# A change to a kernel

A Trainium2 kernel in raw Bass. Each change is traced through the code before it is run; then its result is given, and at the end why.

## The inputs

From the reference program:

~~~python
D_MODEL = 1024
BATCH = 1
SEQ = 512
DEPTH = 1
N_MIXERS = 2
RMS_EPS = 1e-6
MLA_HEADS = 8
QK_NOPE_DIM = 128
QK_ROPE_DIM = 64
V_HEAD_DIM = 128
Q_LORA_RANK = 384
KV_LORA_RANK = 256
ROPE_THETA = 10000.0
Q_BLOCK = 128
MLA_WIDTH = MLA_HEADS * V_HEAD_DIM
MLA_QK_DIM = QK_NOPE_DIM + QK_ROPE_DIM
MLA_IN_WIDTH = Q_LORA_RANK + KV_LORA_RANK + QK_ROPE_DIM + MLA_WIDTH
HYENA_WIDTH = D_MODEL
HYENA_ORDER = 2
SHORT_CONV = 3
POS_EMB_DIM = 33
POS_BANDS = (POS_EMB_DIM - 1) // 2
FILTER_HIDDEN = 64
N_DIRS = 2
DECAY_TARGET = 1e-2
FAST_DECAY_PCT = 0.3
SLOW_DECAY_PCT = 1.5
MIN_DECAY = math.log(DECAY_TARGET) / SLOW_DECAY_PCT
MAX_DECAY = math.log(DECAY_TARGET) / FAST_DECAY_PCT
FILTER_OUT_GAIN = 0.05
HYENA_IN_WIDTH = (HYENA_ORDER + 1) * HYENA_WIDTH + HYENA_WIDTH
GLA_HEADS = 4
GLA_DK = D_MODEL // 2
GLA_DV = D_MODEL
GLA_GATE_RANK = 16
GLA_TAU = 16.0
GLA_CHUNK = 64
DSA_HEADS = 8
DSA_HEAD_DIM = 128
DSA_LATENT = 256
IDX_HEADS = 8
IDX_DIM = 64
DSA_TOPK = 256
def setup_inputs(seed=0):
    out = dict(first_inputs(seed))
    for name, value in second_inputs(seed + 1).items():
        if name != "x":
            out[name + "_2"] = value
    return out
def setup_inputs(seed=0):
    import zlib
    import numpy as np
    out = dict(_drawn_inputs(seed))
    spreads = {}
    factors = {'l0_norm': 8.0,
     'l0_q_norm': 8.0,
     'l0_kv_norm': 8.0,
     'final_norm': 10.643,
     'gla_w_gate_up_2': 3.104,
     'gla_b_gate_2': 8.0,
     'gla_norm_g_2': 19.182,
     'dsa_kv_norm_g_2': 4.52,
     'norm2_g_2': 8.96}
    for name, (base, spread) in spreads.items():
        noise = np.random.default_rng([zlib.crc32(name.encode()), seed]).standard_normal(out[name].shape)
        drawn = base * np.exp(spread * noise) if base else spread * noise
        out[name] = __import__('jax').numpy.asarray(drawn.astype(out[name].dtype))
    for name, factor in factors.items():
        out[name] = (out[name] * factor).astype(out[name].dtype)
    return out
~~~

## The kernel

This version passes the check below. Parts that the changes do not touch are left out, as marked.

~~~python
from contextlib import ExitStack
import numpy as np
import concourse.bass as bass
from concourse import mybir
F32 = mybir.dt.float32
F32R = mybir.dt.float32r
U32 = mybir.dt.uint32
ALU = mybir.AluOpType
ACT = mybir.ActivationFunctionType
AXX = mybir.AxisListType.X
P = 128
T = 512
NT = 4
EPS = 1e-6
ITEM = 2048
H = 8
# ... lines 17 to 23 stand in the diff
LN = 16448
GLA_STEPS = [("project", 0), ("project", 1), ("mix", 0), ("project", 2), ("mix", 1), ("project", 3), ("mix", 2),
# ... lines 26 to 47 left out
IT = {}
for _i, (_name, _k, _) in enumerate(PLAN):
# ... lines 50 to 52 left out
class Sig:
    def __init__(self, sem, by=1):
        self.sem, self.by, self.n, self.at, self.counting = sem, by, 0, {}, True
    def begin(self):
        self.n, self.counting = 0, False
    def of(self, step):
        self.n += self.by
        if self.counting:
            assert step not in self.at, step
            self.at[step] = self.n
        assert self.at[step] == self.n, step
        return self.sem
    def __getitem__(self, step):
        return self.sem, self.at.get(step, 1) if self.counting else self.at[step]
    def all(self):
        return self.sem, max(self.at.values(), default=0)
# ... lines 69 to 71 left out
    def wait_ge(self, *steps):
        for sem, value in steps:
            if self.passed.get(sem.name, 0) < value:
                self.passed[sem.name] = value
                self.engine.wait_ge(sem, value)
class Counted:
    def then_inc(self, sem, by=1):
        return self
    def matmul(self, *args, **kwargs):
        return self
    def wait_ge(self, *args):
        return self
# ... lines 84 to 88 left out
        self.free, self.of = free, {}
    def fill(self, q, step):
        b, emptied = self.free.pop(0)
        self.of[step] = b
        for sig, name in emptied:
            q.wait_ge(sig[name])
        return b
    def give(self, step, *emptied):
        self.free.append((self.of[step], emptied))
class Local:
    def __init__(self, L, at=0):
        self.L, self.at = L, at
    def __call__(self, n):
        ap = self.L[:, self.at:self.at + n]
        self.at += n
        assert self.at <= LN, self.at
        return ap
def F(ap):
    return ap.bitcast(F32)
def mul(e, o, a, b, start, stop=False):
    return e.matmul(o, a, b, start=start, stop=stop, skip_group_check=True)
def mul3(e, o, a, b, start, stop=False):
    mul(e, o, a[0], b[0], start)
    mul(e, o, a[0], b[1], False)
    return mul(e, o, a[1], b[0], False, stop)
class Parts:
    def __init__(self, base, n, first=0):
        self.base, self.n, self.first = base, n, first
# ... lines 117 to 119 left out
def build(nc, ins, out):
    ctx = ExitStack()
    with ctx:
        def sb(name, n, dt=F32):
            return ctx.enter_context(nc.sbuf_tensor(name, [P, n], dt))
        sigs = []
        def sig(name, by=1):
            sigs.append(Sig(ctx.enter_context(nc.semaphore(name)), by))
            return sigs[-1]
# ... lines 129 to 135 stand in the diff
        ada = sb("ada", 48)
# ... lines 137 to 149 stand in the diff
        def V(name, j):
            o, _ = VEC[name]
# ... lines 152 to 156 left out
        ident, ones, iota = C("ident"), C("ones"), C("iota")
# ... lines 158 to 160 left out
        X, Y = Parts(xhl, 4096), Parts(yhl, 4096)
        CQ, CK = Parts(yhl, 2560), Parts(yhl, 2560, 3)
# ... lines 163 to 171 left out
        put_gates = [sig(f"put_gates{i}", 16) for i in range(2)]
        put_hidden = [sig(f"put_hidden{i}", 16) for i in range(2)]
        put_out = sig("put_out", 16)
        act_hi, dve_lo = sig("act_hi"), sig("dve_lo")
# ... lines 176 to 179 left out
        pe_sel, act_sel, dve_sel, pool_sel = (sig(n) for n in ("pe_sel", "act_sel", "dve_sel", "pool_sel"))
        pe_dsa, act_dsa, dve_dsa, pool_dsa = (sig(n) for n in ("pe_dsa", "act_dsa", "dve_dsa", "pool_dsa"))
# ... lines 182 to 187 stand in the diff
            r, n = i % NR, PLAN[i][2]
            return raw[:, r * ITEM:r * ITEM + n]
# ... lines 190 to 223 left out
        def chunk(i, c, width=256):
            hi, lo = hi_lo(i)
            def at(k):
                o = k * width + c * P
                return hi[:, o:o + P], lo[:, o:o + P]
            return at
        def project(e, q, b, i, c, src, ready, nk=8, width=256):
            q.wait_ge(act_hi[i, 1], dve_lo[i, 1])
            return mm3(e, q, b, chunk(i, c, width), src, ready, nk)
# ... lines 233 to 247 left out
        def copy(e, dst, src):
            return e.activation(dst, src, ACT.Copy)
        loc = Local(L)
        cq, ckv, kpe, gate = loc(1536), loc(1024), loc(T), loc(4096)
# ... lines 252 to 255 left out
        R = l0_dg
# ... lines 257 to 360 left out
        def vector_l0(e, q):
            q.wait_ge(in_vec["vec"])
            for k in range(8):
# ... lines 364 to 368 left out
                hi, lo = X(k)
# ... lines 370 to 373 left out
            for ch in range(15):
# ... lines 375 to 389 left out
                        e.tensor_tensor(latent(j), b, R, ALU.mult).then_inc(dve_l0.of(("leave", j)))
                    elif j == 5:
                        e.tensor_tensor(kpe, b, cosT, ALU.mult).then_inc(dve_l0.of(("leave", j)))
                    elif j == 6:
                        e.tensor_tensor(l0_pet, b, sinT, ALU.mult).then_inc(dve_l0.of(("leave", j)))
# ... lines 395 to 406 left out
                if ch == 8:
# ... lines 408 to 422 left out
                    for j in range(5):
                        hi, lo = CQ(j)
# ... lines 425 to 434 left out
        loc = Local(L)
# ... lines 436 to 456 left out
        def tensor_mla(e, q):
            def head(hd):
# ... lines 459 to 471 left out
                if j == 1:
                    spent[iq] = pe_mla, ("q", hd)
                    hi, lo = hi_lo(ikv)
# ... lines 475 to 485 left out
            def scores(hd):
                j = hd % 2
                rows = slice(64 * j, 64 * j + 64)
# ... lines 489 to 535 left out
        def scalar_mla(e, q):
# ... lines 537 to 549 left out
            def soften(hd):
                for qt in range(NT):
# ... lines 552 to 555 left out
                    e.activation(mla_p[qt][hd % 2], mla_banks.of["s", hd, qt], ACT.Exp, bias=st[:, 1:2], scale=mla_scale,
                                 accum_out=st[:, 2:3]).then_inc(act_mla.of(("exp", hd, qt)))
# ... lines 558 to 576 left out
        def vector_mla(e, q):
# ... lines 578 to 617 left out
            def finish(hd):
# ... lines 619 to 623 left out
                hi, lo = Y0(hd)
# ... lines 625 to 642 left out
        loc = Local(L)
        out_dg, out_tmp = loc(T), loc(4 * T)
        out_sum = [loc(T), loc(T)]
        out_part = [out_tmp[:, i * T:(i + 1) * T] for i in range(4)]
# ... lines 647 to 697 left out
        def modulate_act(e, q, act, dve, shift, x_spent):
            for k in range(9):
                if k < 8:
                    t = out_part[k % 4]
                    q.wait_ge(dve["gain", k], dve["mod"])
                    e.activation(t, t, ACT.Identity, bias=AD(shift, k), scale=mod[:, k:k + 1]
                                 ).then_inc(act.of(("shifted", k)))
                if k >= 1:
                    q.wait_ge(act["shifted", k - 1], x_spent)
                    copy(e, X(k - 1)[0], out_part[(k - 1) % 4]).then_inc(act.of(("x", k - 1)))
        def modulate_dve(e, q, act, dve, R):
            for k in range(10):
                if k < 8:
                    if k >= 4:
                        q.wait_ge(act["x", k - 4], dve["x", k - 4])
                    e.tensor_tensor(out_part[k % 4], xt(k), R, ALU.mult).then_inc(dve.of(("gain", k)))
                if k >= 2:
                    hi, lo = X(k - 2)
                    q.wait_ge(act["x", k - 2])
                    e.tensor_tensor(lo, out_part[(k - 2) % 4], F(hi), ALU.subtract).then_inc(dve.of(("x", k - 2)))
        def vector_out(e, q):
            q.wait_ge(pe_mla.all(), act_mla.all())
# ... lines 720 to 757 left out
        loc = Local(L)
# ... lines 759 to 764 left out
        S = [loc(256) for _ in range(7)]
# ... lines 766 to 773 left out
        def tensor_gla(e, q):
# ... lines 775 to 786 left out
            def first(h):
# ... lines 788 to 798 left out
                hi, lo = hi_lo(i)
# ... lines 800 to 809 left out
            def mix(h):
# ... lines 811 to 831 left out
                for c in range(7):
                    o = 256 * (c // 2 % 2)
                    rows = slice(64 * (c % 2), 64 * (c % 2) + 64)
# ... lines 835 to 869 left out
        def scalar_gla(e, q):
# ... lines 871 to 876 left out
            e.activation(iw.rearrange("p (t h) -> p t h", t=4),
                         gla_banks.of["iw"][:, 0:P].rearrange("p (t h) -> p t h", t=4)[:, :, 16:24], ACT.Copy,
                         scale=8.0 ** -0.5).then_inc(act_gla.of("iw"))
            def first(h):
# ... lines 881 to 897 left out
            def mix(h):
# ... lines 899 to 905 left out
                bv = gla_banks.of["at", h].rearrange("p (t q) -> p t q", t=4)
# ... lines 907 to 932 left out
        def vector_gla(e, q):
            split_lo(e, q, 21)
            q.wait_ge(in_rel["rel"])
            def first(h):
# ... lines 937 to 1008 left out
        loc = Local(L, keep)
# ... lines 1010 to 1014 left out
        loc = Local(L, keep + 1024)
# ... lines 1016 to 1155 left out
        loc = Local(L, keep2)
# ... lines 1157 to 1308 left out
        def vector_dsa(e, q):
# ... lines 1310 to 1332 left out
            def finish(hd):
                hi, lo = Y(hd)
# ... lines 1335 to 1375 left out
        loc = Local(L, keep)
# ... lines 1377 to 1381 left out
        def xe_ready(k):
            return act_mix["x", k], dve_mix["x", k]
# ... lines 1384 to 1432 left out
        def vector_mix(e, q):
# ... lines 1434 to 1436 left out
            for m in range(8):
# ... lines 1438 to 1441 left out
                e.tensor_tensor(g, mix_banks.of["bb", m], g, ALU.mult).then_inc(dve_mix.of(("bb", m)))
                q.wait_ge(dve_mix["bb", m])
                e.tensor_tensor(y, y, g, ALU.add).then_inc(dve_mix.of(("ym sum", m)))
                hi, lo = X(m)
# ... lines 1446 to 1448 left out
            for m in range(8):
# ... lines 1450 to 1452 left out
                e.scalar_tensor_tensor(xt(m), mix_banks.of["out", m], AD(2, m), xt(m), ALU.mult, ALU.add
                                       ).then_inc(dve_mix.of(("x3", m)))
            e.scalar_tensor_tensor(mod[:, 0:8], ada[:, 32:40], 1.0, n_vec["norm2_g_2"], ALU.add, ALU.mult
                                   ).then_inc(dve_mix.of("mod"))
            q.wait_ge(pe_mix["sum"])
            e.tensor_scalar(stat_a[:, 0:4], mix_banks.of["sum"][:, 0:4], 1.0 / 1024, EPS, ALU.mult, ALU.add
                            ).then_inc(dve_mix.of("mean"))
            q.wait_ge(act_mix["root"])
            e.reciprocal(stat_a[:, 0:4], stat_a[:, 0:4]).then_inc(dve_mix.of("recip"))
            q.wait_ge(dve_mix["recip"])
            diagonals(e, stat_a, 0, out_dg, dve_mix, "diagonal")
            q.wait_ge(pe_mix["R"])
            modulate_dve(e, q, act_mix, dve_mix, mix_banks.of["R"])
        def pool_mix_sums(e, q):
            q.wait_ge(pe_dsa.all(), dve_dsa.all())
# ... lines 1468 to 1488 stand in the diff
            for n, (x, top, at, left) in enumerate(rows):
                q.wait_ge(done[name, n, "top 8"])
# ... lines 1491 to 1506 left out
        def tensor_pq(e, q):
            for h in range(9):
                if h < 8:
# ... lines 1510 to 1516 stand in the diff
                    p = pq_q[(h - 1) % 2]
                    q.wait_ge(in_keys["keys"])
                    for c in range(2):
                        b = pq_banks.fill(q, ("s", h - 1, c))
                        q.wait_ge(act_pq["q", h - 1, c])
                        for qt in range(NT):
                            m = mul(e, b[:, qt * P:(qt + 1) * P], p[:, c * T + qt * P:c * T + (qt + 1) * P],
                                    skT[:, c * P:(c + 1) * P], qt == 0)
# ... lines 1525 to 1531 stand in the diff
                    for c in range(2):
                        q.wait_ge(pe_pq["q", h, c])
                        if h >= 2:
                            q.wait_ge(pe_pq["s", h - 2, 1])
                        copy(e, pq_q[h % 2][:, c * T:(c + 1) * T], pq_banks.of["q", h, c]).then_inc(act_pq.of(("q", h, c)))
# ... lines 1537 to 1543 left out
        def vector_pq(e, q):
            q.wait_ge(act_mix.all())
            for h in range(9):
                if h < 8:
                    split_lo(e, q, IT["w_pq", h] + 1)
                if h > 0:
                    for c in range(2):
                        q.wait_ge(act_pq["s", h - 1, c])
                        for t0 in (0, 2):
                            if h < 8 or c + t0 == 0:
                                pick_keys(e, q, dve_pq, h - 1, c, t0)
# ... lines 1555 to 1607 stand in the diff
                pick_keys(e, q, dve_u, 7, c, t0)
                yield
            q.wait_ge(dve_u[("keys", 7, 1, 2), 1, "at 16"])
            e.tensor_copy(i16, i16.bitcast(U32)).then_inc(dve_u.of("i16"))
            q.wait_ge(dve_u["i16"])
# ... lines 1613 to 1621 stand in the diff
                                        v16v[:, 1, qt, h, :].unsqueeze(1).broadcast_to([P, 16, 16]), ALU.add
                                        ).then_inc(dve_u.of(("pairs", qt, h)))
                    yield
                    q.wait_ge(dve_u["pairs", qt, h0 + 1])
# ... lines 1626 to 1629 left out
                q.wait_ge(dve_u[("pairs", qt, 6), 1, "at 16"])
                e.tensor_scalar(hi16.bitcast(U32), cidx.bitcast(U32), 4, None, ALU.logical_shift_right
                                ).then_inc(dve_u.of(("row", qt)))
# ... lines 1633 to 1638 stand in the diff
                        hs = slice(64 * half, 64 * half + 64)
                        q.wait_ge(dve_u[name, qt, "place"])
                        if half or s:
                            q.wait_ge(dve_u[(name, qt, "half") if half else ("first", qt)])
                        e.tensor_tensor(bg3, fi[:, hs].unsqueeze(2).broadcast_to([P, 64, 16]),
                                        iota[:, 0:16].unsqueeze(1).broadcast_to([P, 64, 16]), ALU.is_equal
                                        ).then_inc(dve_u.of((name, qt, half, "equal")))
                        q.wait_ge(dve_u[name, qt, half, "equal"])
# ... lines 1647 to 1661 stand in the diff
                                ).then_inc(dve_u.of(("best", qt)))
                yield
                yield
                q.wait_ge(act_u["exp", qt])
# ... lines 1666 to 1694 stand in the diff
                load_raw(e, q, 85 + 2 * g)
            load_group(e, q, 2)
        def tensor_u(e, q):
            chosen = pe_select(e, q)
            for g in range(NG):
# ... lines 1700 to 1702 left out
                for n in range(4):
                    i, bb = IT["U", 2 * g + n // 2], n % 2
                    b = u_banks.fill(q, ("h", g, n))
# ... lines 1706 to 1712 stand in the diff
                    u_banks.give(("h", g, n), (act_u, ("h", g, n)))
                    if bb:
# ... lines 1715 to 1717 left out
        def scalar_u(e, q):
            chosen, v = act_select(e, q), act_gated(e, q, 0)
            q.wait_ge(dve_pq[("keys", 6, 1, 2), 1, "at 16"], pe_pq.all())
            for g in range(NG):
                if g == NG - 2:
                    for _ in chosen:
                        pass
                for n in range(4):
# ... lines 1726 to 1736 stand in the diff
                    if g == NG - 1:
# ... lines 1738 to 1744 stand in the diff
                    for _ in chosen:
                        pass
                for n in range(4):
                    i, bb = IT["U", 2 * g + n // 2], n % 2
                    if bb == 0:
                        split_lo(e, q, i + 1)
# ... lines 1751 to 1762 stand in the diff
            if g >= RING:
                q.wait_ge(act_v["a", g - RING, 3], dve_v["a", g - RING, 3])
            q.wait_ge(put_hidden[g % 2][g])
# ... lines 1766 to 1783 stand in the diff
            hv = h.rearrange("p (b c t) -> p b c t", b=4, t=CT)
            gv = g_ring[g % RING].rearrange("p (c b t) -> p b c t", b=4, t=CT)
            for n in range(4):
# ... lines 1787 to 1793 stand in the diff
            for g in range(NG):
                for i in (IT["V", 2 * g] + 4, IT["V", 2 * g] + 5):
# ... lines 1796 to 1802 left out
            q.wait_ge(put_out.all(), put_gates[0].all(), put_gates[1].all(), put_hidden[0].all(), put_hidden[1].all())
        def tensor_v(e, q):
            y = [v_banks.fill(q, ("y", m)) for m in range(8)]
            for g in range(NG):
                for m in range(8):
                    i = IT["V", 2 * g + m // 4]
                    hi, lo = hi_lo(i)
# ... lines 1810 to 1820 stand in the diff
            square_sums(e, q, b, 0, v_sum, True)
            q.wait_ge(act_v["square", 7])
            square_sums(e, q, b, 0, v_sq[0], False).then_inc(pe_v.of("sum"))
# ... lines 1824 to 1832 left out
        def scalar_v(e, q):
            for g in range(NG):
                v = act_gated(e, q, g + 1) if g + 1 < NG else iter(())
                for m in range(8):
# ... lines 1837 to 1839 left out
                    if g == NG - 1:
# ... lines 1841 to 1843 left out
                        e.activation(v_sq[(m - 1) % 2] if m else v_sum, xt(m), ACT.Square).then_inc(act_v.of(("square", m)))
                    next(v, None)
            q.wait_ge(dve_v["mean"])
            e.activation(stat_a[:, 0:4], stat_a[:, 0:4], ACT.Sqrt).then_inc(act_v.of("root"))
            q.wait_ge(dve_v["recip"], dve_lo[len(PLAN) - 1, 1])
            for qt in range(NT):
# ... lines 1850 to 1864 stand in the diff
                        e.tensor_scalar(xt(m), xt(m), V("final_norm_g_2", m), None, ALU.mult
                                        ).then_inc(dve_v.of(("last gain", m)))
                    next(v, None)
            q.wait_ge(pe_v["sum"])
            e.tensor_scalar(stat_a[:, 0:4], v_banks.of["sum"][:, 0:4], 1.0 / 1024, EPS, ALU.mult, ALU.add
                            ).then_inc(dve_v.of("mean"))
            q.wait_ge(act_v["root"])
            e.reciprocal(stat_a[:, 0:4], stat_a[:, 0:4]).then_inc(dve_v.of("recip"))
            q.wait_ge(dve_v["recip"], act_hi[len(PLAN) - 1, 1])
            for qt in range(NT):
                q.wait_ge(pe_v["out", qt, 1])
                e.tensor_scalar(yo[:, qt * 1024 + 512:(qt + 1) * 1024], v_banks.of["out", qt, 1], stat_a[:, qt:qt + 1], None,
                                ALU.mult).then_inc(dve_v.of(("out", qt)))
# ... lines 1878 to 1905 left out
        def vector_program(e):
# ... lines 1907 to 1910 left out
            vector_gla(e, q)
            vector_sel(e, q)
# ... lines 1913 to 1920 stand in the diff
            pool_out_sums(e, q)
            pool_gla_masks(e, q)
# ... lines 1923 to 1928 stand in the diff
            sync_l0(e, q)
            sync_mla(e, q)
# ... lines 1931 to 1955 left out
            gpsimd_program(e)
        @block.sync
# ... lines 1958 to 1964 stand in the diff
        w = np.concatenate([w[:, c] for c in chunks], axis=1)
        n = w.shape[1] // 256
# ... lines 1967 to 2004 left out
    gq, gk, gv, gr, glow, dq, dkv, iq, ik, iw, za, zb = (
# ... lines 2006 to 2008 left out
    ch = []
# ... lines 2010 to 2013 left out
    for name, at, n in (("w_za", za, 1024), ("w_zb", zb, 1024), ("w_dkv", dkv, 256), ("w_iq", iq, 512),
                        ("w_dq", dq, 1024)):
# ... lines 2016 to 2020 left out
    r["w_ukuv"] = np.concatenate([uk, uv], axis=-1).transpose(0, 2, 1, 3).reshape(8, P, 512)
    r["gate_up"] = a["gla_w_gate_up_2"][0]
# ... lines 2023 to 2028 stand in the diff
    from concourse.bass_utils import run_bass_kernel_spmd as run
    nc = bacc.Bacc("TRN2", target_bir_lowering=False, num_devices=1)
# ... lines 2031 to 2036 left out
~~~

## The check

Each version is built for the chip and then run in the instruction-level simulator with its race detector on. The run must end, and the outputs must be finite and agree with the reference within bounds. A version can fail by a data race, a semaphore race, a deadlock, NaN or inf, wrong values, a read of memory that it has not written, or a refusal by the build. The simulator fills memory that was never written with NaN and refuses most reads of bytes that still belong to an earlier tile.

## Change 1, to the kernel above

~~~diff
--- before.py
+++ after.py
@@ -17,7 +17,11 @@
 NEG = -1e30
 FILL = -1e38
 TAKEN = -3e38
-CT = 16
+ND = 3
+TD = ND * P
+BLOCKS = (3, 0, 1, 2)
+RROW = 4
+CT = 32
 NR = 3
 NG = 32
 RING = 3
@@ -129,7 +133,6 @@
         raw = sb("raw", NR * ITEM)
         whl = sb("whl", 4 * ITEM, F32R)
         xhl = sb("xhl", 8192, F32R)
-        yhl = sb("yhl", 8192, F32R)
         XT = sb("XT", 4096)
         cst = sb("cst", NCONST)
         vec = sb("vec", NVEC)
@@ -137,13 +140,15 @@
         mod = sb("mod", 16)
         stat = sb("stat", 32)
         skT = sb("skT", 256)
-        L = sb("L", LN)
+        low = ctx.enter_context(ExitStack())
+        yhl = low.enter_context(nc.sbuf_tensor("yhl", [P, 8192], F32R))
+        L = low.enter_context(nc.sbuf_tensor("L", [P, LN], F32))
         psum = [ctx.enter_context(nc.psum_tensor(f"bank{i}", [P, 512], F32))[:, :] for i in range(8)]
         free = [(b, ()) for b in psum]
         l0_banks, mla_banks, out_banks, gla_banks, sel_banks = (Banks(free) for _ in range(5))
         dsa_banks, mix_banks, pq_banks, u_banks, v_banks = (Banks(free) for _ in range(5))
-        gates = nc.dram_tensor("gates", (T // CT, P, P * CT), F32).ap()
-        hidden = nc.dram_tensor("hidden", (NG, P, 2048), F32).ap()
+        gates = nc.dram_tensor("gates", (TD // CT, P, P * CT), F32).ap()
+        hidden = nc.dram_tensor("hidden", (NG, P, 4 * TD), F32).ap()
         def C(name):
             o, n = CONST[name]
             return cst[:, o:o + n]
@@ -182,6 +187,8 @@
         pe_mix, act_mix, dve_mix, pool_mix = (sig(n) for n in ("pe_mix", "act_mix", "dve_mix", "pool_mix"))
         pe_pq, act_pq, dve_pq = (sig(n) for n in ("pe_pq", "act_pq", "dve_pq"))
         pe_u, act_u, dve_u = (sig(n) for n in ("pe_u", "act_u", "dve_u"))
+        in_row = [sig(f"in_row{i}", 16) for i in range(RROW)]
+        dve_row = sig("dve_row")
         pe_v, act_v, dve_v, pool_v = (sig(n) for n in ("pe_v", "act_v", "dve_v", "pool_v"))
         spent = {}
         def raw_at(i):
@@ -1468,21 +1475,27 @@
             for m in range(1, 7):
                 q.wait_ge(act_mix["square", m], pool_mix["sum", m - 1] if m > 1 else act_mix["square", 0])
                 e.tensor_tensor(mix_sum, mix_sum, mix_sq[(m - 1) % 3], ALU.add).then_inc(pool_mix.of(("sum", m)))
-        loc = Local(L)
-        iaT, ibT, gT = loc(T), loc(T), loc(T)
-        room = loc(2048)
+        low.close()
+        h_tok, y_tok = sb("h_tok", 1024)[:, :], sb("y_tok", 1024)[:, :]
+        row_at, row_gate, row_a = sb("row_at", P, U32)[:, :], sb("row_gate", P)[:, :], sb("row_a", P)[:, :]
+        row = [sb(f"row{i}", 1024)[:, :] for i in range(RROW)]
+        h_both = sb("h_both", 2 * 4 * TD)
+        h_stage = [h_both[:, 0:4 * TD], h_both[:, 4 * TD:8 * TD]]
+        choice = ctx.enter_context(ExitStack())
+        def ch_sb(name, n, dt=F32):
+            return choice.enter_context(nc.sbuf_tensor(name, [P, n], dt))[:, :]
+        iabT, gT = ch_sb("iabT", 2 * TD).rearrange("p (s t) -> p s t", s=2), ch_sb("gT", TD)
+        room = ch_sb("room", 2048)
         cand, big = room[:, 0:1024], room[:, 1024:2048]
-        wk = loc(256)
-        v16, i16 = loc(2 * 4 * P), loc(2 * 4 * P)
-        best, cidx, hi16, lo16, fi, fg = (loc(P) for _ in range(6))
-        tot = loc(16)
+        wk, v16, i16 = ch_sb("wk", 256), ch_sb("v16", 2 * 4 * P), ch_sb("i16", 2 * 4 * P)
+        best, cidx, hi16, lo16, fi, fg, f_row = (ch_sb(n, P) for n in ("best", "cidx", "hi16", "lo16", "fi", "fg", "f_row"))
+        tot = ch_sb("tot", 16)
         v16v = v16.rearrange("p (s t h k) -> p s t h k", s=2, t=4, h=8)
         i16v = i16.rearrange("p (s t h k) -> p s t h k", s=2, t=4, h=8)
-        oh_a, oh_b = [loc(P) for _ in range(6)], [loc(P) for _ in range(6)]
-        h_stage = [loc(2048) for _ in range(2)]
-        g_stage = [loc(P * CT) for _ in range(2)]
-        pq_q = [h_stage[0][:, 0:1024], room[:, 0:1024]]
-        pq_s = [h_stage[0][:, 1024:2048], room[:, 1024:2048]]
+        one_hot = [room[:, n * 1024:(n + 1) * 1024].rearrange("p (s j b) -> p s j b", s=2, j=4) for n in range(2)]
+        g_stage = [ch_sb(f"g_stage{n}", P * CT) for n in range(2)]
+        pq_q = [h_both[:, 0:1024], room[:, 0:1024]]
+        pq_s = [h_both[:, 1024:2048], room[:, 1024:2048]]
         def pick16(e, q, done, name, rows):
             for n, (x, top, at, left) in enumerate(rows):
                 e.max(top[:, 0:8], x).then_inc(done.of((name, n, "top 8")))
@@ -1510,7 +1523,19 @@
                     i = IT["w_pq", h]
                     for c in range(2):
                         b = pq_banks.fill(q, ("q", h, c))
-                        project(e, q, b, i, c, X, xe_ready).then_inc(pe_pq.of(("q", h, c)))
+                        if h + c == 0:
+                            flat = [pq_banks.fill(q, ("h", n)) for n in range(2)]
+                            q.wait_ge(act_hi[i, 1], dve_lo[i, 1])
+                            for k in range(8):
+                                q.wait_ge(*xe_ready(k))
+                                m = mul3(e, b, chunk(i, c)(k), X(k), k == 0, k == 7)
+                                e.transpose(flat[k // 4][:, k % 4 * P:(k % 4 + 1) * P], out_part[k % 4][:, TD:T], ident
+                                            ).then_inc(pe_pq.of(("h", k)))
+                            for n in range(2):
+                                pq_banks.give(("h", n), (act_pq, ("h", n)))
+                        else:
+                            m = project(e, q, b, i, c, X, xe_ready)
+                        m.then_inc(pe_pq.of(("q", h, c)))
                         pq_banks.give(("q", h, c), (act_pq, ("q", h, c)))
                     spent[i] = pe_pq, ("q", h, 1)
                 if h > 0:
@@ -1525,7 +1550,9 @@
                         m.then_inc(pe_pq.of(("s", h - 1, c)))
                         pq_banks.give(("s", h - 1, c), (act_pq, ("s", h - 1, c)))
         def scalar_pq(e, q):
-            q.wait_ge(dve_mix.all(), pool_mix.all())
+            q.wait_ge(dve_mix.all(), pool_mix.all(), pe_pq["h", 7])
+            for n in range(2):
+                copy(e, h_tok[:, n * T:(n + 1) * T], pq_banks.of["h", n]).then_inc(act_pq.of(("h", n)))
             for h in range(9):
                 if h < 8:
                     split_hi(e, q, IT["w_pq", h] + 1)
@@ -1555,53 +1582,71 @@
         def pe_select(e, q):
             for _ in range(3):
                 yield
-            for qt in range(NT):
+            for qt in BLOCKS:
                 for _ in range(8):
                     yield
                 for name in ("first", "second", "gate"):
                     for _ in range(5 if name == "gate" else 4):
                         yield
-                    b = u_banks.fill(q, (name, qt))
-                    q.wait_ge(dve_u[name, qt])
-                    e.transpose(b[:, 0:P], fg, ident).then_inc(pe_u.of((name, qt)))
-                    u_banks.give((name, qt), (act_u, (name, qt)))
+                    if qt < ND:
+                        b = u_banks.fill(q, (name, qt))
+                        q.wait_ge(dve_u[name, qt])
+                        e.transpose(b[:, 0:P], fg, ident).then_inc(pe_u.of((name, qt)))
+                        u_banks.give((name, qt), (act_u, (name, qt)))
                 yield
-                for t0 in range(qt * P, (qt + 1) * P, 4):
+                if qt < ND:
                     yield
-                    b = u_banks.fill(q, ("gates", t0))
-                    for j in range(4):
-                        t = t0 + j
-                        q.wait_ge(dve_u["one-hot", t])
-                        mul(e, b[:, j * P:(j + 1) * P], oh_a[t % 6], oh_b[t % 6], j == 0).then_inc(pe_u.of(("one-hot", t)))
-                    u_banks.give(("gates", t0), (act_u, ("gates", t0)))
+                    for t0 in range(qt * P, (qt + 1) * P, 4):
+                        yield
+                        b = u_banks.fill(q, ("gates", t0))
+                        q.wait_ge(act_u["one-hot", t0])
+                        for j in range(4):
+                            oh = one_hot[t0 // 4 % 2]
+                            m = mul(e, b[:, j * P:(j + 1) * P], oh[:, 0, j], oh[:, 1, j], j == 0)
+                        m.then_inc(pe_u.of(("one-hot", t0)))
+                        u_banks.give(("gates", t0), (act_u, ("gates", t0)))
         def act_select(e, q):
+            def leave(t0):
+                ch, at = t0 // CT, t0 % CT
+                stage = g_stage[ch % 2]
+                q.wait_ge(pe_u["one-hot", t0])
+                if ch >= 2:
+                    q.wait_ge(put_gates[ch % 2][ch - 2])
+                copy(e, stage.rearrange("p (b t) -> p b t", t=CT)[:, :, at:at + 4],
+                     u_banks.of["gates", t0].rearrange("p (t b) -> p b t", t=4)).then_inc(act_u.of(("gates", t0)))
+                if at == CT - 4:
+                    q.wait_ge(act_u["gates", t0])
+                    e.dma_start(gates[ch], stage).then_inc(put_gates[ch % 2].of(ch), 16)
             for _ in range(3):
                 yield
-            for qt in range(NT):
+            for qt in BLOCKS:
                 for _ in range(8):
                     yield
-                for name, dst in (("first", iaT), ("second", ibT), ("gate", gT)):
+                for name in ("first", "second", "gate"):
                     if name == "gate":
                         yield
                         q.wait_ge(dve_u["best", qt])
                         e.activation(fi, best, ACT.Exp).then_inc(act_u.of(("exp", qt)))
                     for _ in range(4):
                         yield
-                    q.wait_ge(pe_u[name, qt])
-                    copy(e, dst[:, qt * P:(qt + 1) * P], u_banks.of[name, qt][:, 0:P]).then_inc(act_u.of((name, qt)))
+                    if qt < ND:
+                        s = slice(qt * P, (qt + 1) * P)
+                        q.wait_ge(pe_u[name, qt])
+                        copy(e, gT[:, s] if name == "gate" else iabT[:, 0 if name == "first" else 1, s],
+                             u_banks.of[name, qt][:, 0:P]).then_inc(act_u.of((name, qt)))
                 yield
-                for t0 in range(qt * P, (qt + 1) * P, 4):
-                    ch, at = t0 // CT, t0 % CT
-                    stage = g_stage[ch % 2]
+                if qt < ND:
+                    for t0 in range(qt * P, (qt + 1) * P, 4):
+                        yield
+                        oh = one_hot[t0 // 4 % 2]
+                        q.wait_ge(dve_u["one-hot", t0])
+                        for j in range(4):
+                            m = e.activation(oh[:, 1, j], oh[:, 1, j], ACT.Copy, scale=gT[:, t0 + j:t0 + j + 1])
+                        m.then_inc(act_u.of(("one-hot", t0)))
+                        if t0 > qt * P:
+                            leave(t0 - 4)
                     yield
-                    q.wait_ge(pe_u["one-hot", t0 + 3])
-                    if ch >= 2:
-                        q.wait_ge(put_gates[ch % 2][ch - 2])
-                    copy(e, stage.rearrange("p (b t) -> p b t", t=CT)[:, :, at:at + 4],
-                         u_banks.of["gates", t0].rearrange("p (t b) -> p b t", t=4)).then_inc(act_u.of(("gates", t0)))
-                    if at == CT - 4:
-                        q.wait_ge(act_u["gates", t0])
-                        e.dma_start(gates[ch], stage).then_inc(put_gates[ch % 2].of(ch), 16)
+                    leave((qt + 1) * P - 4)
         def dve_select(e, q):
             for c, t0 in ((0, 2), (1, 0), (1, 2)):
                 q.wait_ge(act_pq["s", 7, c])
@@ -1613,9 +1658,11 @@
             cv = cand.rearrange("p (h i j) -> p h i j", h=4, i=16)
             bgv = big.rearrange("p (h k j) -> p h k j", h=4, k=16)
             bg3 = big.rearrange("p (m j) -> p m j", j=16)
-            bv, fv, gv = (a.rearrange("p (h k) -> p h k", h=8) for a in (best, fi, fg))
+            bv, fv = (a.rearrange("p (h k) -> p h k", h=8) for a in (best, fi))
             q.wait_ge(pe_pq.all())
-            for qt in range(NT):
+            for n, qt in enumerate(BLOCKS):
+                if n > 1:
+                    q.wait_ge(pe_u["one-hot", BLOCKS[n - 1] * P + P - 4])
                 for h0 in range(0, 8, 2):
                     for h in (h0, h0 + 1):
                         e.tensor_tensor(cv[:, h % 4], v16v[:, 0, qt, h, :].unsqueeze(2).broadcast_to([P, 16, 16]),
@@ -1633,6 +1680,7 @@
                 e.tensor_scalar(lo16.bitcast(U32), cidx.bitcast(U32), 15, None, ALU.bitwise_and
                                 ).then_inc(dve_u.of(("column", qt)))
                 for s, (name, at) in enumerate((("first", hi16), ("second", lo16))):
+                    dst = f_row if qt == ND and s == 0 else fg
                     q.wait_ge(dve_u["column", qt])
                     e.tensor_copy(fi, at.bitcast(U32)).then_inc(dve_u.of((name, qt, "place")))
                     for half in range(2):
@@ -1647,15 +1695,18 @@
                         e.tensor_tensor(bgv, bgv, i16v[:, s, qt, 4 * half:4 * half + 4, :].unsqueeze(2)
                                         .broadcast_to([P, 4, 16, 16]), ALU.mult).then_inc(dve_u.of((name, qt, half, "of")))
                         q.wait_ge(dve_u[name, qt, half, "of"])
-                        if s:
+                        if qt < ND and s:
                             q.wait_ge(pe_u["first", qt])
-                        elif qt:
-                            q.wait_ge(pe_u["gate", qt - 1])
-                        e.tensor_reduce(fg[:, hs], bg3, AXX, ALU.add
+                        elif n > 1:
+                            q.wait_ge(pe_u["gate", BLOCKS[n - 1]])
+                        e.tensor_reduce(dst[:, hs], bg3, AXX, ALU.add
                                         ).then_inc(dve_u.of((name, qt) if half else (name, qt, "half")))
                         yield
                     yield
                     yield
+                if qt == ND:
+                    q.wait_ge(dve_u["second", qt])
+                    e.scalar_tensor_tensor(row_at, f_row, float(P), fg, ALU.mult, ALU.add).then_inc(dve_u.of("row at"))
                 e.tensor_copy(tot[:, 0:8], bv[:, :, 0]).then_inc(dve_u.of(("most", qt)))
                 q.wait_ge(dve_u["most", qt])
                 e.tensor_tensor(bv, bv, tot[:, 0:8].unsqueeze(2).broadcast_to([P, 8, 16]), ALU.subtract
@@ -1666,29 +1717,66 @@
                 e.tensor_reduce(tot[:, 0:8], fv, AXX, ALU.add).then_inc(dve_u.of(("total", qt)))
                 q.wait_ge(dve_u["total", qt])
                 e.reciprocal(tot[:, 8:16], tot[:, 0:8]).then_inc(dve_u.of(("share", qt)))
-                q.wait_ge(dve_u["share", qt], pe_u["second", qt])
-                e.tensor_tensor(gv, fv, tot[:, 8:16].unsqueeze(2).broadcast_to([P, 8, 16]), ALU.mult
+                q.wait_ge(dve_u["share", qt])
+                if qt < ND:
+                    q.wait_ge(pe_u["second", qt])
+                e.tensor_tensor((fg if qt < ND else row_gate).rearrange("p (h k) -> p h k", h=8), fv,
+                                tot[:, 8:16].unsqueeze(2).broadcast_to([P, 8, 16]), ALU.mult
                                 ).then_inc(dve_u.of(("gate", qt)))
                 yield
                 yield
                 yield
                 yield
-                q.wait_ge(act_u["first", qt], act_u["second", qt], act_u["gate", qt])
-                for t0 in range(qt * P, (qt + 1) * P, 4):
-                    for t in range(t0, t0 + 4):
-                        if t >= 6:
-                            q.wait_ge(pe_u["one-hot", t - 6])
-                        e.tensor_scalar(oh_a[t % 6], iota, iaT[:, t:t + 1], None, ALU.is_equal)
-                        e.tensor_scalar(oh_b[t % 6], iota, ibT[:, t:t + 1], gT[:, t:t + 1], ALU.is_equal, ALU.mult
-                                        ).then_inc(dve_u.of(("one-hot", t)))
+                if qt < ND:
+                    q.wait_ge(act_u["first", qt], act_u["second", qt])
+                    for t0 in range(qt * P, (qt + 1) * P, 4):
+                        if t0 >= qt * P + 8:
+                            q.wait_ge(pe_u["one-hot", t0 - 8])
+                        e.tensor_tensor(one_hot[t0 // 4 % 2],
+                                        iota.unsqueeze(1).unsqueeze(1).broadcast_to([P, 2, 4, P]),
+                                        iabT[:, :, t0:t0 + 4].unsqueeze(3).broadcast_to([P, 2, 4, P]), ALU.is_equal
+                                        ).then_inc(dve_u.of(("one-hot", t0)))
+                        yield
                     yield
+        def pool_rows(e, q):
+            q.wait_ge(dve_u["row at"])
+            for n in range(2 * P):
+                if n >= RROW:
+                    q.wait_ge(dve_row[n - RROW])
+                e.indirect_dma_start(row[n % RROW], None, ins["U_rows" if n < P else "V_rows"],
+                                     bass.IndirectOffsetOnAxis(row_at[:, n % P:n % P + 1], 0)
+                                     ).then_inc(in_row[n % RROW].of(n), 16)
+        def act_rows(e, q):
+            q.wait_ge(dve_row[P - 1])
+            e.activation(row_a, row_a, ACT.Gelu).then_inc(act_u.of("row hidden"))
+        def dve_rows(e, q):
+            for n in range(P):
+                t = row[n % RROW]
+                q.wait_ge(in_row[n % RROW][n], act_pq["h", 1])
+                e.scalar_tensor_tensor(t, t, 1.0, h_tok, ALU.mult, ALU.mult, accum_out=row_a[:, n:n + 1]
+                                       ).then_inc(dve_row.of(n))
+                yield
+            for _ in range(4):
+                yield
+            q.wait_ge(act_u["row hidden"], dve_u["gate", ND])
+            e.tensor_tensor(row_a, row_a, row_gate, ALU.mult).then_inc(dve_u.of("row a"))
+            q.wait_ge(dve_u["row a"])
+            for n in range(P):
+                t, a = row[n % RROW], row_a[:, n:n + 1]
+                q.wait_ge(in_row[n % RROW][P + n])
+                if n == 0:
+                    e.tensor_scalar(y_tok, t, a, None, ALU.mult).then_inc(dve_row.of(P + n))
+                else:
+                    q.wait_ge(dve_row[P + n - 1])
+                    e.scalar_tensor_tensor(y_tok, t, a, y_tok, ALU.mult, ALU.add).then_inc(dve_row.of(P + n))
+                yield
         def select_after(j, bb):
             return bb == 1 or j == 0
         def sync_u(e, q):
             for g in range(NG):
                 if g == NG - 2:
-                    q.wait_ge(pe_u["one-hot", T - 1], dve_u["one-hot", T - 1], act_u["gates", T - 4],
-                              *[put_gates[i][T // CT - 2 + i] for i in range(2)])
+                    q.wait_ge(pe_u["one-hot", TD - 4], dve_u["one-hot", TD - 4], act_u["gates", TD - 4],
+                              *[put_gates[i][TD // CT - 2 + i] for i in range(2)])
                     load_group(e, q, 0)
                     load_group(e, q, 1)
                 load_raw(e, q, 84 + 2 * g)
@@ -1706,7 +1794,7 @@
                     q.wait_ge(act_hi[i, 1], dve_lo[i, 1])
                     at = chunk(i, 0, P)
                     for k in range(8):
-                        m = mul3(e, b, at(8 * bb + k), X(k), k == 0, k == 7)
+                        m = mul3(e, b[:, 0:TD], at(8 * bb + k), X(k, 0, TD), k == 0, k == 7)
                         if k == 3:
                             next(chosen, None)
                     m.then_inc(pe_u.of(("h", g, n)))
@@ -1726,11 +1814,13 @@
                     i, bb = IT["U", 2 * g + n // 2], n % 2
                     if bb == 0:
                         split_hi(e, q, i + 1)
+                    if g == NG - 2 and n == 0:
+                        act_rows(e, q)
                     next(chosen, None)
                     q.wait_ge(pe_u["h", g, n])
                     if g >= 2:
                         q.wait_ge(put_hidden[g % 2][g - 2])
-                    e.activation(h_stage[g % 2][:, n * T:(n + 1) * T], u_banks.of["h", g, n], ACT.Gelu
+                    e.activation(h_stage[g % 2][:, n * TD:(n + 1) * TD], u_banks.of["h", g, n][:, 0:TD], ACT.Gelu
                                  ).then_inc(act_u.of(("h", g, n)))
                     if select_after(n // 2, bb):
                         next(chosen, None)
@@ -1738,7 +1828,7 @@
                         next(v, None)
                 q.wait_ge(act_u["h", g, 3])
                 e.dma_start(hidden[g], h_stage[g % 2]).then_inc(put_hidden[g % 2].of(g), 16)
-        def vector_u(e, q):
+        def vector_u(e, q, rows):
             chosen, v = dve_select(e, q), dve_gated(e, q, 0)
             for g in range(NG):
                 if g == NG - 2:
@@ -1751,12 +1841,17 @@
                     next(chosen, None)
                     if select_after(n // 2, bb):
                         next(chosen, None)
+                    if g >= 4:
+                        next(rows, None)
+                        if n == 3:
+                            next(rows, None)
                     if g == NG - 1:
                         next(v, None)
-        loc = Local(L)
-        g_ring = [loc(2048) for _ in range(RING)]
-        h_ring = [g_stage[0], g_stage[1], h_stage[0]]
-        v_sq, v_sum = [loc(T), loc(T)], loc(T)
+        choice.close()
+        ag = sb("ag", 2 * 8 * TD, F32R)
+        g_ring = [sb(f"g_ring{n}", 4 * TD)[:, :] for n in range(RING)]
+        h_ring = [sb(f"h_ring{n}", 4 * TD)[:, :] for n in range(2)] + [h_stage[0]]
+        v_sq, v_sum = [h_stage[1][:, 0:T], h_stage[1][:, T:2 * T]], h_stage[1][:, 2 * T:3 * T]
         gates_of = gates.rearrange("c a (g x) -> g a c x", x=4 * CT)
         yo = raw[:, 0:4096]
         def load_group(e, q, g):
@@ -1766,18 +1861,18 @@
             if g == 2:
                 q.wait_ge(put_hidden[0][NG - 2])
             e.dma_start(h_ring[g % RING], hidden[g]).then_inc(in_hidden[g % RING].of(g), 16)
-            e.dma_start(g_ring[g % RING].rearrange("p (c x) -> p c x", c=T // CT), gates_of[g]
+            e.dma_start(g_ring[g % RING].rearrange("p (c x) -> p c x", c=TD // CT), gates_of[g]
                         ).then_inc(in_gates[g % RING].of(g), 16)
         def a_at(g, n, part):
-            o = g % 2 * 4096 + part * 2048 + n * T
-            return yhl[:, o:o + T]
+            o = (g % 2 * 8 + part * 4 + n) * TD
+            return ag[:, o:o + TD]
         def act_gated(e, q, g):
             h = h_ring[g % RING]
             for n in range(4):
                 q.wait_ge(dve_v["gated", g, n])
                 if g >= 2:
                     q.wait_ge(pe_v["y", g - 2, 7])
-                copy(e, a_at(g, n, 0), h[:, n * T:(n + 1) * T]).then_inc(act_v.of(("a", g, n)))
+                copy(e, a_at(g, n, 0), h[:, n * TD:(n + 1) * TD]).then_inc(act_v.of(("a", g, n)))
                 yield
         def dve_gated(e, q, g):
             h = h_ring[g % RING]
@@ -1787,7 +1882,7 @@
                 q.wait_ge(in_gates[g % RING][g], in_hidden[g % RING][g])
                 e.tensor_tensor(hv[:, n], hv[:, n], gv[:, n], ALU.mult).then_inc(dve_v.of(("gated", g, n)))
                 q.wait_ge(act_v["a", g, n], dve_v["gated", g, n])
-                e.tensor_tensor(a_at(g, n, 1), h[:, n * T:(n + 1) * T], F(a_at(g, n, 0)), ALU.subtract
+                e.tensor_tensor(a_at(g, n, 1), h[:, n * TD:(n + 1) * TD], F(a_at(g, n, 0)), ALU.subtract
                                 ).then_inc(dve_v.of(("a", g, n)))
                 yield
         def sync_v(e, q):
@@ -1810,11 +1905,13 @@
                     q.wait_ge(act_hi[i, 1], dve_lo[i, 1], act_v["a", g, 3], dve_v["a", g, 3])
                     for n in range(4):
                         s = slice(n * 512 + m % 4 * P, n * 512 + (m % 4 + 1) * P)
-                        x = mul3(e, y[m], (hi[:, s], lo[:, s]), (a_at(g, n, 0), a_at(g, n, 1)), g == 0 and n == 0,
+                        x = mul3(e, y[m][:, 0:TD], (hi[:, s], lo[:, s]), (a_at(g, n, 0), a_at(g, n, 1)), g == 0 and n == 0,
                                  g == NG - 1 and n == 3)
                     x.then_inc(pe_v.of(("y", g, m)))
                     spent[i] = pe_v, ("y", g, m)
+            q.wait_ge(dve_row[2 * P - 1])
             for m in range(8):
+                e.transpose(y[m][:, TD:T], y_tok[:, m * P:(m + 1) * P], ident).then_inc(pe_v.of(("y", m)))
                 v_banks.give(("y", m), (dve_v, ("x4", m)))
             b = v_banks.fill(q, "sum")
             q.wait_ge(pool_v["sum", 6])
@@ -1850,15 +1947,19 @@
                 q.wait_ge(pe_v["out", qt, 0])
                 e.activation(yo[:, qt * 1024:qt * 1024 + 512], v_banks.of["out", qt, 0], ACT.Copy, scale=stat_a[:, qt:qt + 1]
                              ).then_inc(act_v.of(("out", qt)))
-        def vector_v(e, q):
+        def vector_v(e, q, rows):
             for g in range(NG):
                 v = dve_gated(e, q, g + 1) if g + 1 < NG else iter(())
                 for m in range(8):
                     i = IT["V", 2 * g + m // 4]
                     if m % 4 == 0 and i + 1 < len(PLAN):
                         split_lo(e, q, i + 1)
+                    if m % 2 == 0 or m == 7 and g < 24:
+                        next(rows, None)
                     if g == NG - 1:
-                        q.wait_ge(pe_v["y", g, m])
+                        for _ in rows:
+                            pass
+                        q.wait_ge(pe_v["y", m])
                         e.scalar_tensor_tensor(xt(m), v_banks.of["y", m], AD(5, m), xt(m), ALU.mult, ALU.add
                                                ).then_inc(dve_v.of(("x4", m)))
                         q.wait_ge(act_v["square", m])
@@ -1913,8 +2014,9 @@
             vector_dsa(e, q)
             vector_mix(e, q)
             vector_pq(e, q)
-            vector_u(e, q)
-            vector_v(e, q)
+            rows = dve_rows(e, q)
+            vector_u(e, q, rows)
+            vector_v(e, q, rows)
         def gpsimd_program(e):
             q = Waits(e)
             pool_l0_sums(e, q)
@@ -1923,6 +2025,7 @@
             pool_sel_masks(e, q)
             pool_dsa_biases(e, q)
             pool_mix_sums(e, q)
+            pool_rows(e, q)
             pool_v_sums(e, q)
         def sync_program(e):
             q = Waits(e)
@@ -1958,7 +2061,8 @@
         def _(e):
             sync_program(e)
 _INS = ["xT", "consts", "vecs", "rope", "gate_up", "skT", "l0_in", "l0_uq", "l0_ukv", "l0_out", "w_ada", "c_rows", "w_small",
-        "w_gla", "w_za", "w_ba", "w_dkv", "w_iq", "w_dq", "w_ukuv", "w_zb", "w_bb", "w_out", "w_pq", "U", "V"]
+        "w_gla", "w_za", "w_ba", "w_dkv", "w_iq", "w_dq", "w_ukuv", "w_zb", "w_bb", "w_out", "w_pq", "U", "V",
+        "U_rows", "V_rows"]
 def layouts(inputs):
     a = {k: np.asarray(v) for k, v in inputs.items()}
     def cols(w, chunks):
@@ -2023,6 +2127,7 @@
     r["skT"] = np.concatenate([a["peer_sub_keys_1_2"][0].T, a["peer_sub_keys_2_2"][0].T], axis=1)
     r["U"] = a["peer_u_2"][0].reshape(P, 64, 2, 8, P).transpose(1, 4, 2, 3, 0).reshape(64, P, 2048)
     r["V"] = a["peer_v_2"][0].reshape(P, 32, 4, 2, 512).transpose(1, 3, 0, 2, 4).reshape(64, P, 2048)
+    r["U_rows"], r["V_rows"] = a["peer_u_2"][0], a["peer_v_2"][0]
     return {k: np.ascontiguousarray(v) for k, v in r.items()}
 def kernel(**inputs):
     import concourse.bacc as bacc
~~~

### Trace

1. Hunks in order.
- Constants: `ND=3`, `TD=384`, `BLOCKS=(3,0,1,2)`, `RROW=4`, `CT=32`.
- `yhl` and `L` move into the `low` stack; `gates` becomes (12,128,4096), `hidden` (32,128,1536).
- New semaphores `in_row0..3` (by 16) and `dve_row`.
- `low.close()`; new tensors `h_tok`, `y_tok`, `row*`, `h_both`; the `choice` stack holds `iabT`, `gT`, `room`, `v16`, `i16`, `g_stage`; `one_hot` aliases `room`.
- `tensor_pq`: transposes of `out_part[k % 4][:, TD:T]` into two `flat` banks; `scalar_pq` copies them to `h_tok`.
- `pe_select`, `act_select`, `dve_select`: block order, batched one-hots, `leave`, `row_at`, `row_gate`.
- New `pool_rows`, `act_rows`, `dve_rows`; `sync_u` waits use `TD`.
- U and V matmuls narrowed to `TD`, with `X(k, 0, TD)`.
- `choice.close()`; `ag`, `g_ring`, `h_ring` allocated; `v_sq`, `v_sum` alias `h_stage[1]`.
- `tensor_v` transposes `y_tok`; `vector_v` drives `rows`; new inputs `U_rows`, `V_rows`.

2. Space, in 4-byte words per partition. After `low.close()` the budget freed is 8192+16448=24640. Persistent new tensors: 2048+384+4096+3072=9600. `choice`: 768+384+2048+256+2048+896+16+8192=14608, total 24208. After `choice.close()`: 6144+4608+3072=13824, total 23424. Both peaks stay under 24640, so space does not grow.

3. `X(k, 0, TD)`: `Parts.__call__` is in lines 117 to 119, left out; no finding rests on it.

4. The new transposes read `out_part[k % 4][:, TD:T]`. TensorE first passes `xe_ready(k)`, which is `act_mix["x", k], dve_mix["x", k]`. So the buffer holds shifted chunk k at the moment those fire. Who writes it next? In `modulate_dve`:
`e.tensor_tensor(out_part[k % 4], xt(k), R, ALU.mult)`, for k>=4 behind `q.wait_ge(act["x", k - 4], dve["x", k - 4])` only.
The diff does not touch `modulate_dve` or `modulate_act`, both printed in full.

5. Running VectorE's loop: trip 0 gain 0 into part 0; trip 1 gain 1; trip 2 gain 2, then x 0; trip 3 gain 3, x 1; trip 4 waits on `act["x",0]`, `dve["x",0]`, then gain 4 overwrites `out_part[0]`. TensorE at k=0 waits on the same two events, issues three matmuls, then the transpose that reads `out_part[0]`. Does anything place gain 4 after that transpose? The transpose increments `pe_pq["h", 0]`; the only printed wait on any `pe_pq["h", k]` is `pe_pq["h", 7]` in `scalar_pq`, which ScalarE reaches after its mix stage. VectorE waits on no TensorE semaphore inside `modulate_dve`; its last one is `pe_mix["R"]`, before the loop. The write and the read have common predecessors and no edge between them. The Trainium skill, "Trainium Architecture — The Big Picture", states that engines run independently and are ordered only by semaphores, and that unsynchronised access to the same memory is a hazard. This is a data race on SBUF.

6. The same holds for k=1,2,3 against gains 5,6,7, and for ScalarE's in-place `e.activation(t, t, ACT.Identity, ...)` of chunk k+4, which waits only on `dve["gain", k], dve["mod"]`. For k=4..7 there is no later gain, so those reads see the final contents. If TensorE reads late, `h_tok` columns 0..511 hold chunk 4..7 data, scaled or half shifted, so values would be wrong too, after the race.

7. Is the order reversed instead, the transpose always after gain 4? TensorE's wait at k=0 covers `dve_lo[i, 1]` for the first `w_pq` item. `vector_pq` splits item `IT["w_pq", h] + 1`, so item h=0 was split in an earlier stage (those lines are left out). If that split came after `modulate_dve`, the transposes of k=0..3 would be ordered but read chunks 4..7: wrong values. `modulate_dve` is the last call of `vector_mix`, followed by `vector_pq`, whose first split is item 1. The split of item 0 therefore precedes `modulate_dve`, and the race stands.

8. New tensors over the bytes of `L` and `yhl`. `out_part` lies at `L` words 512..2560. With `yhl` allocated before `L`, the first 9600 words run to about `L` word 1408 if allocation restarts at `yhl`; placement is the builder's and is not shown. ScalarE writes `h_tok` and `pq_q[0]` after `dve_mix.all(), pool_mix.all(), pe_pq["h", 7]`, so all transposes are complete by then. `out_part` was written under the name `L` and is read before those writes.

9. PSUM in `tensor_pq`: `b` plus two `flat` banks, distinct. Four fp32 transposes go to disjoint columns of one bank, with SBUF operands; nothing accumulates there. `m.then_inc(pe_pq.of(("q",0,0)))` is attached to the last matmul, issued before transpose 7, but numbered after `("h", 7)`. The counts: h0..h6 give 1..7, the last matmul brings 8, transpose 7 brings 9. The table says `("h",7)`=8 and `("q",0,0)`=9. So `pe_pq["h", 7]` is met by the matmul's increment, before transpose 7 need complete. ScalarE's copy of `flat[1]` can then overlap transpose 7 in the same bank. This corrects step 8: only transposes 0..6 are covered. It is a second data race, later than step 5.

10. `one_hot` aliases `cand` and `big`. For n>1 VectorE waits on `pe_u["one-hot", BLOCKS[n-1]*P+P-4]` before rewriting `cand`; n=1 follows block 3, which builds no one-hots. Slot reuse waits on `t0 - 8`. ScalarE reads `gT` as scale after its own copy; `dve_u["one-hot"]` follows only `first` and `second`, so that read has no printed wait on `act_u["gate", qt]`, a possible later race.

11. Rows: `pool_rows` refills slot `n % 4` after `dve_row[n - 4]`; one semaphore per slot. Steps of `rows` in `vector_u`: 5 per group from g=4, 130 by the end of g=29, so all 128 hidden rows are issued before `act_rows` at g=30. `vector_v` drains the rest before `pe_v["y", m]`, and TensorE waits on `dve_row[255]`. No cycle shows there.

12. `tensor_v`: the closing transposes write columns 384..511 after accumulation has ended in each bank, and `x4` waits on `pe_v["y", m]`. Those close.

13. Ranking. No printed line forces a refusal by the build; the indirect DMA is issued from GpSimd, which is its engine. The earliest fault in run order is step 5: VectorE's gain 4 against TensorE's transpose of `out_part[0]`, unordered on every schedule. The misnumbered wait of step 9 comes after transpose 6, later than that pair. The forecast is a data race.

Verdict before the run: it fails with a data race (chance of passing: 4 in 100).

### Result

The version failed with a data race.

~~~text
RaceCondition: Single-core race (core 0)
WRITE(L) without proper synchronization with prior op READ(L) which is PE instruction #3720, but this WRITE is only synchronized with PE instructions through #3716.
Prior Instruction I-4367 :  PE Matmult out=[dt.float32@bank1_set:[[512, 128], [1, 128]]] in=[dt.float32@cst_set:[[1408, 128], [1, 128]], dt.float32@L_set+896:[[16448, 128], [1, 128]]] start_tensor_calc=True stop_tensor_calc=True is_transpose=True tile_size=(128, 128) tile_position=(0, 0)  update:S[pe_pq]++1
Current Instruction I-16828 : DVE TensorTensor wait:S[dve_mix]>=43 out=[dt.float32@L_set+512:[[16448, 128], [1, 512]]] in=[dt.float32@XT_set+2048:[[4096, 128], [1, 512]], dt.float32@bank2_set:[[512, 128], [1, 512]]] op=AluOpType.mult  update:S[dve_mix]++1
~~~

## Trying a fix

Steps 4 and 5 found this fault. The WRITE at `L_set+512` is VectorE's gain 4 (`XT_set+2048`, `dve_mix>=43`); the prior READ, PE #3720 at `L_set+896`, is the transpose for k=0. The repair supplies that missing edge and mends steps 9 and 10 too.

~~~diff
--- before.py
+++ after.py
@@ -713,9 +713,11 @@
                     q.wait_ge(act["shifted", k - 1], x_spent)
                     copy(e, X(k - 1)[0], out_part[(k - 1) % 4]).then_inc(act.of(("x", k - 1)))
-        def modulate_dve(e, q, act, dve, R):
+        def modulate_dve(e, q, act, dve, R, read=None):
             for k in range(10):
                 if k < 8:
                     if k >= 4:
                         q.wait_ge(act["x", k - 4], dve["x", k - 4])
+                        if read is not None:
+                            q.wait_ge(read["h", k - 4])
                     e.tensor_tensor(out_part[k % 4], xt(k), R, ALU.mult).then_inc(dve.of(("gain", k)))
                 if k >= 2:
@@ -1470,5 +1472,5 @@
             diagonals(e, stat_a, 0, out_dg, dve_mix, "diagonal")
             q.wait_ge(pe_mix["R"])
-            modulate_dve(e, q, act_mix, dve_mix, mix_banks.of["R"])
+            modulate_dve(e, q, act_mix, dve_mix, mix_banks.of["R"], pe_pq)
         def pool_mix_sums(e, q):
             q.wait_ge(pe_dsa.all(), dve_dsa.all())
@@ -1529,7 +1531,7 @@
                             for k in range(8):
                                 q.wait_ge(*xe_ready(k))
-                                m = mul3(e, b, chunk(i, c)(k), X(k), k == 0, k == 7)
                                 e.transpose(flat[k // 4][:, k % 4 * P:(k % 4 + 1) * P], out_part[k % 4][:, TD:T], ident
                                             ).then_inc(pe_pq.of(("h", k)))
+                                m = mul3(e, b, chunk(i, c)(k), X(k), k == 0, k == 7)
                             for n in range(2):
                                 pq_banks.give(("h", n), (act_pq, ("h", n)))
@@ -1640,5 +1642,5 @@
                         yield
                         oh = one_hot[t0 // 4 % 2]
-                        q.wait_ge(dve_u["one-hot", t0])
+                        q.wait_ge(dve_u["one-hot", t0], act_u["gate", qt])
                         for j in range(4):
                             m = e.activation(oh[:, 1, j], oh[:, 1, j], ACT.Copy, scale=gT[:, t0 + j:t0 + j + 1])
~~~

Gain k+4 now waits for transpose k, and ScalarE's in-place shift follows that gain. Transpose k needs only x k, issued two trips before gain k+4, so no cycle arises unless one of the three bank fills waits on a late gain; the reported order, read before write, speaks against that. Transposes now precede the matmuls, so both counts match issue order. A hidden fault in the row or one-hot path remains the main risk. Chance of passing: 66 in 100.

The patched version passed the check.

The run confirms that the edges close the reported race and that no hidden fault stops the check; it was not run on a chip. It is a cure. It gives up VectorE running gains 4..7 ahead of TensorE. Whether a bank fill waits on a late gain rested on left-out lines; the run ended, so no such cycle arose. "needs only x k" is false: `q.wait_ge(act_hi[i, 1], dve_lo[i, 1])` also precedes the transposes.

## Why change 1 failed

The rule: a write must be ordered by semaphore waits, directly or through a chain of them, after every earlier reader of its bytes on another engine. The race detector enforces it, and the Trainium skill, "Trainium Architecture — The Big Picture", states that engines are ordered only by semaphores.

Before the change, the printed readers of `out_part` in this stage were ScalarE's shift and `copy` and VectorE's subtract, and the two `"x"` waits covered them.

A chip is exposed too: a late transpose would put chunk k+4 into `h_tok` (not run).

The trace in hindsight. Step 5 decided it. Step 8's "all transposes are complete by then" is false, and step 9 corrected it. The sums of steps 2 and 11 recount correctly.

Steps 3 and 7 rested on left-out lines, step 8 on a guessed placement. The result settles 3 and 7: the kernel built, and the pair is unordered.

The patched version also mends both later findings. It issues each transpose ahead of its chunk's matmuls, so that `("h", 7)` and `("q", 0, 0)` are numbered as they are issued (step 9), and adds `act_u["gate", qt]` (step 10). Whether either alone would fail the check was not run.

To carry over. When a change adds a reader on another engine to a buffer that a loop reuses, find the next write to the bytes it reads and check that waits, direct or through a chain, place that write after the new reader's completion. Where semaphore values come from a counter in code order, check that `then_inc` is numbered in the order the instructions are issued.
